# A change to a kernel

A Trainium2 kernel in raw Bass. Each change is traced through the code before it is run; then its result is given, and at the end why.

## The inputs

From the reference program:

~~~python
D_MODEL = 1024
BATCH = 1
SEQ = 512
DEPTH = 2
GRID_W = 64
CTX_LEN = 256
N_MIXERS = 2
D_FF = 4 * D_MODEL
N_MOD = 6
NORM_EPS = 1e-6
MLA_HEADS = 8
MLA_NOPE = 128
MLA_ROPE = 64
MLA_V = 128
MLA_Q_RANK = 384
MLA_KV_RANK = 256
ROPE_BASE = 10000.0
Q_BLOCK = 128
GLA_HEADS = 4
GLA_DK = D_MODEL // 2 // GLA_HEADS
GLA_DV = D_MODEL // GLA_HEADS
GLA_GATE_RANK = 16
GLA_TAU = 16.0
GLA_CHUNK = 64
N_MIXERS_2 = 4
DN_ALPHA = (2.0 * DEPTH) ** 0.25
DN_BETA = (8.0 * DEPTH) ** -0.25
LN_EPS = 1e-5
GDN_HEADS = 8
GDN_DK = D_MODEL // GDN_HEADS
GDN_DV = D_MODEL // GDN_HEADS
GDN_CONV = 4
GDN_CHUNK = 64
RET_HEADS = 4
RET_DK = D_MODEL // RET_HEADS
RET_DV = 2 * D_MODEL // RET_HEADS
RET_CHUNK = 128
RET_ROPE_BASE = 10000.0
GMLP_CHUNK = 128
GMLP_WIDTH = 2 * D_MODEL
GMLP_GROUPS = 8
SB_HEADS = 16
SB_DH = D_MODEL // SB_HEADS
SB_BLOCK = 128
FFN_HIDDEN = ((8 * D_MODEL // 3 + 255) // 256) * 256
FFN_CONV = 3
F32 = jnp.float32
_drawn_inputs = setup_inputs
def setup_inputs(seed=0):
    out = dict(first_inputs(seed))
    for name, value in second_inputs(seed + 1).items():
        if name != "x":
            out[name + "_2"] = value
    return out
def setup_inputs(seed=0):
    import zlib
    import numpy as np
    out = dict(_drawn_inputs(seed))
    spreads = {}
    factors = {'mla_g_q': 8.0,
     'mla_g_kv': 5.35,
     'gla_b_gate': 3.069,
     'gla_g_o': 51.139,
     'cond_b_2': 34.928,
     'ada_b_2': 4.539,
     'ffn_conv_b_2': 8.0,
     'gdn_norm_w_2': 21.352}
    for name, (base, spread) in spreads.items():
        noise = np.random.default_rng([zlib.crc32(name.encode()), seed]).standard_normal(out[name].shape)
        drawn = base * np.exp(spread * noise) if base else spread * noise
        out[name] = jnp.asarray(drawn.astype(out[name].dtype))
    for name, factor in factors.items():
        out[name] = (out[name] * factor).astype(out[name].dtype)
    return out
~~~

## The kernel

This version passes the check below. Parts that the changes do not touch are left out, as marked.

~~~python
import numpy as np
import concourse.bass as bass
from concourse import mybir
from contextlib import ExitStack
ACT = mybir.ActivationFunctionType
ALU = mybir.AluOpType
F32 = mybir.dt.float32
U32 = mybir.dt.uint32
XY = mybir.AxisListType.XY
P = 128
D = 1024
DB = D // P
CTX, SEQ = 256, 512
T = CTX + SEQ
HALF = T // 2
FF = 4096
FFB = FF // P
HID = 2816
HIDB = HID // P
MLA_H, NOPE, ROPE, Q_RANK, KV_RANK = 8, 128, 64, 384, 256
GLA_H, GLA_DV, GATE_RANK = 4, 256, 16
GDN_H = 8
RET_H, RET_DV = 4, 512
ALPHA = (2.0 * 2) ** 0.25
QT, KT = T // P, T // P
# ... lines 26 to 37 left out
]:
    VEC[_name] = (_rows // P, _rows % P, _n)
# ... lines 40 to 47 stand in the diff
    ("gdn_gate", 1, 0, 2), ("gdn_pair", 4, 4, 50), ("gdn_out", 1, 2, 8),
    ("ffn0_up", 11, 2, 2), ("ffn0_down", 4, 2, 2),
# ... lines 50 to 53 left out
_g = _u = 0
for _s, _n, _gi, _ui in STAGES:
# ... lines 56 to 61 stand in the diff
    ("h0", 8), ("cq", 3), ("ckv", 2), ("y0", 8), ("h0m", 8), ("y0m", 8),
    ("h1", 8), ("y1", 8), ("h1m", 8), ("y1m", 8),
# ... lines 64 to 67 left out
class Steps:
    def __init__(self, eng, sem):
        self.eng, self.sem, self.n, self.it, self.per, self.local = eng, sem, 0, None, 0, 0
    def did(self, ins):
        ins.then_inc(self.sem, 1)
        if self.it is None:
            self.n += 1
        else:
            self.local += 1
    def settle(self):
        v = self.n if self.it is None else self.it * self.per + (self.n + self.local)
        self.eng.wait_ge(self.sem, v)
    def enter(self, it, per):
        self.it, self.per, self.local = it, per, 0
    def leave(self, iterations):
        assert self.local == self.per, (self.local, self.per)
        self.n, self.it = self.n + iterations * self.per, None
def first_and_second_block(nc, A, out):
    ctx = ExitStack()
    with ctx:
        def sb(name, shape, dt=F32):
            return ctx.enter_context(nc.sbuf_tensor(name, shape, dt))
        def sem(name):
            return ctx.enter_context(nc.semaphore(name))
        xT = sb("xT", [P, DB, T])
        hT = sb("hT", [P, DB, T])
        arena = sb("arena", [P, FFB * T])
# ... lines 95 to 103 stand in the diff
        sq = sb("sq", [P, 2, T])
        rstd = sb("rstd", [P, T])
# ... lines 106 to 112 left out
        sc = ctx.enter_context(nc.psum_tensor("sc", [P, 2, 2, 512], F32))
# ... lines 114 to 131 left out
        hid2 = carve(HIDB, SEQ)
# ... lines 133 to 138 left out
        krope = carve(2, T)
# ... lines 140 to 202 left out
        r_v = carve(LT, RET_DV)
        r_gate = carve(4, SEQ)
# ... lines 205 to 210 stand in the diff
        lvl_mask = [tab[:, l * P:(l + 1) * P] for l in range(7)]
        causal, last_row, keep128 = tab[:, 896:1024], tab[:, 1024:1152], tab[:, 1152:1664]
        const_in = sem("const_in")
        x_in = sem("x_in")
        gate1_in, ab_in = sem("gate1_in"), sem("ab_in")
        tab_in, rtab_in = sem("tab_in"), sem("rtab_in")
        gate2_in = sem("gate2_in")
        out_done = sem("out_done")
        w_loaded = [sem(f"w_loaded{s}") for s in range(2)]
        w_used = sem("w_used")
        acc_ready = sem("acc_ready")
        acc_free = [sem(f"acc_free{s}") for s in range(2)]
# ... lines 223 to 230 stand in the diff
        n_mul, h_ready = sem("n_mul"), sem("h_ready")
        n_mean, n_cent = sem("n_mean"), sem("n_cent")
        lat_ready, krope_ready = sem("lat_ready"), sem("krope_ready")
        qrope_ready, s_ready = sem("qrope_ready"), sem("s_ready")
        p_max, p_exp, p_ready = sem("p_max"), sem("p_exp"), sem("p_ready")
        relu_free = sem("relu_free")
        gl_ready, gG_ready, gE_ready = sem("gl_ready"), sem("gG_ready"), sem("gE_ready")
        gk_ready, gsq_ready = sem("gk_ready"), sem("gsq_ready")
        g_done = sem("g_done")
        d_rows, d_cols, d_ga, d_gc = sem("d_rows"), sem("d_cols"), sem("d_ga"), sem("d_gc")
        d_masked, d_conv, d_silu = sem("d_masked"), sem("d_conv"), sem("d_silu")
        d_sq, d_std, d_norm, d_diff = sem("d_sq"), sem("d_std"), sem("d_norm"), sem("d_diff")
        d_exp, d_lt, d_lm, d_qe = sem("d_exp"), sem("d_lt"), sem("d_lm"), sem("d_qe")
        d_init, d_rr, d_done, d_glr = sem("d_init"), sem("d_rr"), sem("d_done"), sem("d_glr")
# ... lines 245 to 247 left out
        def unit(stage, j):
            return acc[:, (UNIT0[stage] + j) % 2]
# ... lines 250 to 261 left out
        def emptied(eng, stage, it, j):
            u = UNIT0[stage] + j
            eng.wait_ge(acc_free[u % 2], u // 2 + 1 + it * (UNITS[stage] // 2))
        def claim(eng, stage, it, j):
            u = UNIT0[stage] + j
            if u >= 2:
                eng.wait_ge(acc_free[u % 2], u // 2 + it * (UNITS[stage] // 2))
        def free(ins, stage, j):
            ins.then_inc(acc_free[(UNIT0[stage] + j) % 2], 1)
        def col(name, i):
            t, r, _ = VEC[name]
            return cols[:, t, r + i:r + i + 1]
        def vec(name, i, n):
            t, r, _ = VEC[name]
            return cols[:, t, r + i:r + i + n]
# ... lines 277 to 282 stand in the diff
        vec_sources = [
            ("ada_b", rows2(A["ada_b"])), ("c", rows2(A["c"])), ("c_ctx", rows(A["c_ctx"])), ("c_2", rows2(A["c_2"])),
# ... lines 285 to 295 left out
        def _(sp):
            def slot_free(stage, it, j):
                g = GROUP0[stage] + j
                if g >= 2:
                    sp.wait_ge(w_used, g + it * GROUPS[stage])
                return g % 2
            def load(stage, it, j, src, k, n):
                s = slot_free(stage, it, j)
                dst = wring[s][:, 0:k * n].rearrange("p (k n) -> p k n", k=k)
# ... lines 305 to 318 stand in the diff
                    for j in range(2 * its):
                        load(stage, 0, j, wv[:, :, j * n:(j + 1) * n], k, n)
                    return
# ... lines 322 to 336 stand in the diff
                sp.wait_ge(acc_ready, UNIT0["gla_head"] - UNITS["gla_head"] + 8 + it * UNITS["gla_head"])
                sp.dma_start(gate2[:, :, :], w2[:, :, bass.ds(it * P, P)]).then_inc(gate2_in, 16)
                load("gla_head", it, 0, gq[:, :, bass.ds(it * P, P)], DB, P)
                load("gla_head", it, 1, gk[:, :, bass.ds(it * P, P)], DB, P)
                load("gla_head", it, 2, gv[:, :, bass.ds(it * GLA_DV, GLA_DV)], DB, GLA_DV)
# ... lines 342 to 348 stand in the diff
                    load("gdn_pair", it, j, gi[:, :, bass.ds(it * 256 + j * D, 256)], DB, 256)
            in_columns("gdn_out", A["gdn_w_out_2"], 512, DB)
            def ffn(i):
                up = blocks(A["ffn_up_2"][i])
# ... lines 353 to 359 stand in the diff
                load("ret_head", it, 0, ri[:, :, bass.ds(it * 256, 256)], DB, 256)
                load("ret_head", it, 1, ri[:, :, bass.ds(it * 256 + D, 256)], DB, 256)
# ... lines 362 to 367 left out
            for t in range(LT):
                sp.wait_ge(o_moved, t + 1)
                sp.dma_start(out[0, t * P:(t + 1) * P, :], o_tok[:, t, :]).then_inc(out_done, 16)
            sp.wait_ge(out_done, 16 * LT)
        @block.tensor
        def _(pe):
            def group(stage, it, j, k, n):
                s = loaded(pe, stage, it, j)
                begun[0] = True
                return wring[s][:, 0:k * n].rearrange("p (k n) -> p k n", k=k)
            begun = [False]
            def mm(o, lhsT, rhs, start, stop):
                ins = pe.matmul(o, lhsT, rhs, start=start, stop=stop)
                if begun[0]:
                    ins.then_inc(w_used, 1)
                    begun[0] = False
                return ins
            def linear(u, w, m, x, n, nk, rows=P, at=0):
                for k in range(nk):
                    if n == T:
                        for h in range(2):
                            last = mm(u[at:at + rows, h, 0:HALF], w[:, k, m:m + rows],
                                      x(k)[:, h * HALF:(h + 1) * HALF], k == 0, k == nk - 1)
                    else:
                        last = mm(u[at:at + rows, 0, 0:n], w[:, k, m:m + rows], x(k), k == 0, k == nk - 1)
                return last
            def square_sum(name, n):
                _, b0, nb = NORMS[name]
                for b in range(nb):
                    pe.wait_ge(n_sq, b0 + b + 1)
                    s = sq[:, (b0 + b) % 2]
                    if n == T:
                        for h in range(2):
                            last = pe.matmul(sc[:, 0, h, 0:HALF], ones, s[:, h * HALF:(h + 1) * HALF],
                                             start=b == 0, stop=b == nb - 1)
                    else:
                        last = pe.matmul(sc[:, 0, 0, 0:n], ones, s[:, 0:n], start=b == 0, stop=b == nb - 1)
                    last.then_inc(n_used, 1)
# ... lines 406 to 418 left out
            for b in range(DB):
                if b >= 2:
                    pe.wait_ge(x_moved, b - 1)
                for t in range(QT):
# ... lines 423 to 451 stand in the diff
                if j == 3:
                    w = group("mla_in", 0, 1, DB, KV_RANK + ROPE)
# ... lines 454 to 457 left out
            pe.wait_ge(tab_in, 16)
# ... lines 459 to 465 left out
                      stop=True).then_inc(acc_ready, 1)
# ... lines 467 to 473 stand in the diff
                for j, m in ((0, 0), (1, 192)):
                    claim(pe, S, it, j)
                    linear(unit(S, j), wq, m, lambda k: cq[:, k, :], T, 3).then_inc(acc_ready, 1)
                claim(pe, S, it, 2)
                linear(unit(S, 2), wq, 128, lambda k: cq[:, k, :], T, 3, rows=64)
                linear(unit(S, 2), wq, 320, lambda k: cq[:, k, :], T, 3, rows=64, at=64).then_inc(acc_ready, 1)
                wkv = group(S, it, 1, 2, 512)
                for j, m in ((3, 0), (4, 256)):
                    claim(pe, S, it, j)
                    linear(unit(S, j), wkv, m, lambda k: ckv[:, k, :], T, 2).then_inc(acc_ready, 1)
                wv = wkv.rearrange("p k (h s n) -> p k h s n", h=2, s=2)
# ... lines 485 to 507 left out
                def weigh(n):
                    e, t = n // QT, n % QT
                    nk = 2 if t < 2 else KT
                    pe.wait_ge(p_ready, it * 12 + n + 1)
                    claim(pe, S, it, 10 + 2 * n)
                    for k in range(nk):
                        last = pe.transpose(flat(unit(S, 10 + 2 * n))[:, k * P:(k + 1) * P],
                                            prob[:, n % 2, k * P:(k + 1) * P], ident)
                    last.then_inc(acc_ready, 1)
                    emptied(pe, S, it, 10 + 2 * n)
                    claim(pe, S, it, 11 + 2 * n)
                    for k in range(nk):
                        last = pe.matmul(unit(S, 11 + 2 * n)[:, 0, 0:P], vtok[:, k, e * P:(e + 1) * P],
                                         probT[:, n % 2, k * P:(k + 1) * P], start=k == 0, stop=k == nk - 1)
                    last.then_inc(acc_ready, 1)
                scores(0)
# ... lines 524 to 529 stand in the diff
                    if j % per == 0:
                        w = group(stage, 0, j // per, nk, per * P)
                    claim(pe, stage, 0, j)
                    linear(unit(stage, j), w, (j % per) * P, x, n, nk).then_inc(acc_ready, 1)
# ... lines 534 to 540 stand in the diff
                            w = group(up, it, j // 4, DB, 512)
# ... lines 542 to 552 stand in the diff
            mlp(0, T, all_h, lambda k: hid[:, k, :])
# ... lines 554 to 563 left out
            with pe.Fori(0, GLA_H) as it:
# ... lines 565 to 611 left out
                for d in range(2):
                    u = unit(S, 14)[:, d, :]
                    for t in range(LT):
                        a, b = t * P, t * P + 64
                        pe.matmul(u[:, a:a + P], g_kt[:, d, a:a + P], g_qt[:, d, a:a + P], start=True, stop=True)
                        src, dst = (a, b) if d == 0 else (b, a)
# ... lines 618 to 746 left out
                last.then_inc(acc_ready, 1)
# ... lines 748 to 754 stand in the diff
                        claim(pe, up, it, j)
                        for b in range(2):
                            for k in range(DB):
# ... lines 758 to 768 stand in the diff
            ffn(0)
# ... lines 770 to 844 left out
        def _(act):
# ... lines 846 to 860 left out
            def affine(l, q, n, mul0):
                for b in range(DB):
                    act.wait_ge(n_mul, mul0 + b + 1)
                    if n == T:
                        f(hT[:, b, 0:CTX], hT[:, b, 0:CTX], ACT.Identity, scale=dcol[:, l, q, b, 1:2],
                          bias=mod[:, l, 24 * (q // 2) + b, 1:2])
                    f(hT[:, b, CTX:T], hT[:, b, CTX:T], ACT.Identity, scale=dcol[:, l, q, b, 0:1],
                      bias=mod[:, l, 24 * (q // 2) + b, 0:1]).then_inc(h_ready, 1)
            def modulate(l, q, x0):
                for b in range(DB):
                    act.wait_ge(x_ready, x0 + b + 1)
                    f(hT[:, b, CTX:T], xT[:, b, CTX:T], ACT.Identity, scale=dcol[:, l, q, b, 0:1],
                      bias=mod[:, l, 24 * (q // 2) + b, 0:1]).then_inc(h_ready, 1)
            def layer_norm_out(l, i, mul0):
                for b in range(DB):
                    act.wait_ge(n_mul, mul0 + b + 1)
                    f(xT[:, b, CTX:T], xT[:, b, CTX:T], ACT.Identity, scale=col("ln_g_2", (2 * l + i) * DB + b),
                      bias=col("ln_b_2", (2 * l + i) * DB + b)).then_inc(x_ready, 1)
# ... lines 879 to 882 left out
            def const(dst, src, s):
                act.dma_start(dst, src).then_inc(s, 16)
# ... lines 885 to 898 left out
            f(cs[:, :, 1], vec("c_ctx", 0, DB), ACT.Silu).then_inc(c_ready, 1)
# ... lines 900 to 910 stand in the diff
            deviation("h0", T, D)
            act.wait_ge(mod_ready, 1)
# ... lines 913 to 928 left out
            def mlp(i, n):
                up = f"mlp{i}_up"
                with act.Fori(0, 4) as it:
                    for j in range(8):
# ... lines 933 to 935 left out
                        if n == T:
                            ins = f(halves(relu[:, j % 2, :]), u[:, :, 0:HALF], ACT.Relu)
# ... lines 938 to 958 stand in the diff
                st.enter(it, 4)
# ... lines 960 to 963 left out
                act.wait_ge(g_done, it * 1 + 1)
# ... lines 965 to 985 left out
                free(f(rstd[:, 0:SEQ], unit(S, 17)[:, 0, :], ACT.Sqrt, scale=1.0 / GLA_DV, bias=eps[:, 0:1]), S, 17)
# ... lines 987 to 999 stand in the diff
            finished(act, "gdn_gate", 0, 1)
# ... lines 1001 to 1006 left out
            f(sq[0:GDN_H, 0, 0:SEQ], sq[0:GDN_H, 0, 0:SEQ], ACT.Ln, bias=1.0).then_inc(d_ga, 1)
# ... lines 1008 to 1055 left out
            def ffn(i):
                up = f"ffn{i}_up"
                with act.Fori(0, HIDB // 2) as it:
                    finished(act, up, it, 0)
                    act.wait_ge(f_conv, it * 1 + (HIDB // 2 * i + i + 1))
                    free(f(gpad[:, :, 2:SEQ + 2], unit(up, 0), ACT.Copy), up, 0)
                    act.wait_ge(f_conv, it * 1 + (HIDB // 2 * i + i + 2))
                    f(gsilu, gconv, ACT.Silu).then_inc(f_silu, 1)
            layer_norm("gdn_out", "ln0", 0, 0, 32, 32)
            modulate(2, 2, 32)
# ... lines 1066 to 1071 stand in the diff
                finished(act, S, it, 0)
                free(f(r_raw[:, 0], unit(S, 0), ACT.Copy), S, 0)
# ... lines 1074 to 1092 left out
        def _(dve):
            st = Steps(dve, dve_step)
            tt, ts, stt, cp = dve.tensor_tensor, dve.tensor_scalar, dve.scalar_tensor_tensor, dve.tensor_copy
            MUL, ADD, SUB, MIN, MAX = ALU.mult, ALU.add, ALU.subtract, ALU.min, ALU.max
# ... lines 1097 to 1105 left out
            def residual(name, n, l, q):
# ... lines 1107 to 1110 left out
                for b in range(DB):
                    if n == T:
                        stt(xT[:, b, 0:CTX], hT[:, b, 0:CTX], dcol[:, l, q, b, 1:2], xT[:, b, 0:CTX], MUL, ADD)
                    stt(xT[:, b, CTX:T], hT[:, b, CTX:T], dcol[:, l, q, b, 0:1], xT[:, b, CTX:T],
                        MUL, ADD).then_inc(x_ready, 1)
            dve.memset(eps[:, 0:1], 1e-6).then_inc(relu_free, 1)
            dve.memset(eps[:, 1:2], 1e-5 / ALPHA ** 2).then_inc(relu_free, 1)
            dve.wait_ge(vec_turned, 1)
            for t in range(VEC_TILES):
                n = vec_rows[t]
# ... lines 1121 to 1144 stand in the diff
            finished(dve, "mla_in", 0, 5)
            free(cp(halves(kraw[0:64]), unit("mla_in", 5)[0:64, :, 0:HALF]), "mla_in", 5)
            finished(dve, "mla_rope", 0, 0)
            free(cp(halves(qraw), unit("mla_rope", 0)[:, :, 0:HALF]), "mla_rope", 0)
            finished(dve, "mla_rope", 0, 1)
# ... lines 1150 to 1156 stand in the diff
                h = slice(64 * e, 64 * e + 64)
                cp(krope[h, e, 0:CTX], qraw[h, 0:CTX])
                last = tt(krope[h, e, CTX:T], qr[h, CTX:T], ktmp[h, :], ADD)
            last.then_inc(krope_ready, 1)
            for name, x, nb, g in (("cq", cq, 3, "mla_g_q"), ("ckv", ckv, 2, "mla_g_kv")):
                reciprocal_of(name, T)
                for b in range(nb):
                    stt(x[:, b, :], x[:, b, :], col(g, b), rstd[:, :], MUL, MUL).then_inc(lat_ready, 1)
            S = "mla_pair"
            scale = (NOPE + ROPE) ** -0.5
            with dve.Fori(0, MLA_H // 2) as it:
# ... lines 1168 to 1185 left out
                for n in range(2 * QT + 1):
                    e, t, s = n // QT, n % QT, n % 2
                    if n < 2 * QT:
# ... lines 1189 to 1192 left out
                        ts(small[:, s, 1:2], small[:, s, 0:1], -scale, None, MUL).then_inc(p_max, 1)
                    if n:
                        nk = 2 if (n - 1) % QT < 2 else KT
# ... lines 1196 to 1198 left out
                    if n < 2 * QT:
# ... lines 1200 to 1202 left out
                        st.settle()
                        ts(prob[:, s, 0:w], prob[:, s, 0:w], small[:, s, 3:4], None, MUL).then_inc(p_ready, 1)
                    if n:
                        m, u = n - 1, 11 + 2 * (n - 1)
                        finished(dve, S, it, u)
# ... lines 1208 to 1213 stand in the diff
                    if n == T:
                        ins = cp(halves(hT[:, j, :]), unit(stage, j)[:, :, 0:HALF])
# ... lines 1216 to 1218 left out
            def mlp(i, n):
                up, down = f"mlp{i}_up", f"mlp{i}_down"
                with dve.Fori(0, 4) as it:
                    for j in range(8):
# ... lines 1223 to 1230 stand in the diff
                                     unit(down, j)[:, :, 0:HALF])
# ... lines 1232 to 1237 stand in the diff
            mlp(0, T)
            residual("y0m", T, 0, 3)
# ... lines 1240 to 1243 left out
            dve.memset(g_AT[:, :, :], 0.0).then_inc(g_done, 1)
            dve.wait_ge(g_done, 1)
            dve.wait_ge(tab_in, 32)
# ... lines 1247 to 1355 left out
            with dve.Fori(0, GDN_H // 2) as it:
# ... lines 1357 to 1458 left out
                st.did(stt(d_o, d_o, col("gdn_norm_w", 0), d_Y, MUL, MUL))
# ... lines 1460 to 1476 stand in the diff
                    stt(xT[:, b, CTX:T], sc[:, 0, 1, :], -1.0 / D, xT[:, b, CTX:T], MUL, ADD).then_inc(n_cent, 1)
# ... lines 1478 to 1480 left out
            def ffn(i):
                up = f"ffn{i}_up"
                dve.memset(gpad[:, :, 0:2], 0.0).then_inc(f_conv, 1)
                with dve.Fori(0, HIDB // 2) as it:
# ... lines 1485 to 1502 left out
                    dve.wait_ge(f_silu, it * 1 + (HIDB // 2 * i + 1))
                    finished(dve, up, it, 1)
                    free(tt(hid2[:, bass.ds(it * 2, 2), :], gsilu, unit(up, 1), MUL), up, 1)
                st.leave(HIDB // 2)
# ... lines 1507 to 1513 stand in the diff
            tcos, tsin = r_tab[:, 0, :], r_tab[:, 1, :]
# ... lines 1515 to 1589 left out
    last = np.zeros((P, P), f)
# ... lines 1591 to 1607 left out
def kernel(**inputs):
# ... lines 1609 to 1615 left out
    arrays, A = {}, {}
    for name, a in given.items():
        arrays[f"in_{name}"] = a
        A[name] = nc.dram_tensor(f"in_{name}", a.shape, _mybir.dt.from_np(a.dtype), kind="ExternalInput").ap()
# ... lines 1620 to 1623 left out
~~~

## The check

Each version is built for the chip and then run in the instruction-level simulator with its race detector on. The run must end, and the outputs must be finite and agree with the reference within bounds. A version can fail by a data race, a semaphore race, a deadlock, NaN or inf, wrong values, a read of memory that it has not written, or a refusal by the build. The simulator fills memory that was never written with NaN and refuses most reads of bytes that still belong to an earlier tile. The race detector takes semaphore waits and drains, with what follows from them, as order. Queue order serves between TensorE's matmuls and transposes, except in the row-tile case below; on another engine it does not order a compute instruction's write after an earlier compute instruction's read, whatever the distance. It also counts as data races, when nothing orders them, two engines on one PSUM bank and 32-partition quadrant, reads included; two matmuls from different row tiles of one tiling mode into one bank and quadrant; and two Pool instructions in which different Q7 cores both read or both write the same 16 partitions, the cores being counted from each operand's start partition. A wait on an engine's compute instruction covers its earlier compute instructions. Most reads of SBUF or PSUM bytes last written under another tensor's name are refused, padding included.

## Change 1, to the kernel above

~~~diff
--- before.py
+++ after.py
@@ -40,8 +40,8 @@
     _rows += _n
 VEC_TILES = _rows // P
 STAGES = [
-    ("cond", 1, 2, 0), ("ada0", 6, 2, 0), ("ada1", 6, 2, 0), ("ada2", 6, 2, 0), ("ada3", 6, 2, 0),
-    ("mla_in", 1, 2, 6), ("mla_rope", 1, 0, 2), ("mla_pair", 4, 2, 34), ("mla_out", 1, 2, 8),
+    ("ada", 1, 4, 0),
+    ("mla_in", 1, 2, 6), ("mla_rope", 1, 0, 2), ("mla_pair", 4, 6, 34), ("mla_out", 1, 2, 8),
     ("mlp0_up", 4, 2, 8), ("mlp0_down", 4, 2, 2),
     ("gla_gate", 1, 0, 2), ("gla_head", 4, 4, 18), ("gla_out", 1, 2, 8),
     ("mlp1_up", 4, 2, 8), ("mlp1_down", 4, 2, 2),
@@ -56,6 +56,12 @@
     GROUP0[_s], UNIT0[_s], GROUPS[_s], UNITS[_s] = _g, _u, _gi, _ui
     _g, _u = _g + _n * _gi, _u + _n * _ui
     assert _gi % 2 == 0 and _ui % 2 == 0
+MOD_W = 256
+MOD_Q = DB // 2
+MOD_CHUNKS = 6 * D // MOD_W
+MOD_IT, MOD_UNIT = MOD_CHUNKS // 4, MOD_CHUNKS // 8
+MOD_AT = 512 - 96
+COND_AT = MOD_AT - DB
 NORMS = {}
 _b = 0
 for _k, (_s, _n) in enumerate([
@@ -95,9 +101,9 @@
         wring = [sb(f"wring{s}", [P, 4096]) for s in range(2)]
         base_tab = sb("base_tab", [P, 2 * P])
         ident, ones = base_tab[:, 0:P], base_tab[:, P:2 * P]
-        tab = sb("tab", [P, 1664])
+        tab = sb("tab", [P, 2048])
         cols = sb("cols", [P, VEC_TILES, P])
-        cs = sb("cs", [P, DB, 4])
+        cs = sb("cs", [P, DB, 3])
         mod = sb("mod", [P, 4, 48, 2])
         dcol = sb("dcol", [P, 4, 4, DB, 2])
         eps = sb("eps", [P, 2])
@@ -205,6 +211,9 @@
         r_s = carve(LT, SEQ)
         r_o = carve(4, SEQ)
         r_out = carve(16, SEQ)
+        mod_w = tab[:, 0:1024].rearrange("p (s k n) -> p s k n", s=2, k=2)
+        mod_acc = tab[:, 1024:2048].rearrange("p (s v n) -> p s v n", s=2, v=2)
+        mod_psum = sc[:, 1, 1, :]
         rot2, dup, rotdup = tab[:, 0:P], tab[0:64, P:2 * P], tab[0:64, 2 * P:3 * P]
         rcos, rsin = tab[:, 384:384 + SEQ], tab[:, 896:896 + SEQ]
         keep64, tri_fb = tab[:, 0:T], tab[:, T:T + 2 * P]
@@ -223,8 +232,11 @@
         dve_step, act_step = sem("dve_step"), sem("act_step")
         vec_turned, cols_ready = sem("vec_turned"), sem("cols_ready")
         x_turned, x_moved = sem("x_turned"), sem("x_moved")
-        c_ready, cond_done, e_ready = sem("c_ready"), sem("cond_done"), sem("e_ready")
+        c_ready, e_ready = sem("c_ready"), sem("e_ready")
         ada_done, mod_ready = sem("ada_done"), sem("mod_ready")
+        mod_loaded = [sem(f"mod_loaded{s}") for s in range(2)]
+        mod_used = [sem(f"mod_used{s}") for s in range(2)]
+        mod_summed = sem("mod_summed")
         x_ready = sem("x_ready")
         n_sq, n_used = sem("n_sq"), sem("n_used")
         n_std = sem("n_std")
@@ -277,6 +289,8 @@
         def dyncol(name, i):
             t, r, _ = VEC[name]
             return cols[:, t, bass.ds(i + r, 1)]
+        def piece(phase, it, i, q, by=1):
+            return by * ((MOD_CHUNKS * phase + i) * (MOD_Q // 2) + q // 2 + 1) + it * (by * MOD_IT * MOD_Q // 2)
         rows = lambda a: a.rearrange("(r p) -> r p", p=P)
         rows2 = lambda a: a.rearrange("l (r p) -> (l r) p", p=P)
         rows3 = lambda a: a.rearrange("l i (r p) -> (l i r) p", p=P)
@@ -305,14 +319,9 @@
                 sp.dma_start(dst, src).then_inc(w_loaded[s], 16)
             def blocks(w):
                 return w.rearrange("(k p) n -> p k n", p=P)
-            cw = blocks(A["cond_w_2"])
-            for j in range(2):
-                load("cond", 0, j, cw[:, :, j * 512:(j + 1) * 512], DB, 512)
-            for l in range(4):
-                aw = blocks(A["ada_w" if l < 2 else "ada_w_2"][l % 2])
-                with sp.Fori(0, 6) as it:
-                    for j in range(2):
-                        load(f"ada{l}", it, j, aw[:, :, bass.ds(it * 1024 + j * 512, 512)], DB, 512)
+            aw = [blocks(A["ada_w" if l < 2 else "ada_w_2"][l % 2]) for l in range(4)]
+            for j in range(4):
+                load("ada", 0, j, aw[0][:, :, j * 512:(j + 1) * 512], DB, 512)
             def in_columns(stage, w, n, k):
                 wv, its = blocks(w), w.shape[1] // n // 2
                 if dict((s, i) for s, i, _, _ in STAGES)[stage] == 1:
@@ -322,15 +331,32 @@
                 with sp.Fori(0, its) as it:
                     for j in range(2):
                         load(stage, it, j, wv[:, :, bass.ds(it * (2 * n) + j * n, n)], k, n)
+            def down(stage, w, k, phase=None):
+                wv = blocks(w)
+                with sp.Fori(0, 4) as it:
+                    for j in range(2):
+                        load(stage, it, j, wv[:, :, bass.ds(it * (2 * P) + j * P, P)], k, P)
+                        if phase is None:
+                            continue
+                        for i in range(j * MOD_UNIT, (j + 1) * MOD_UNIT):
+                            for q in range(MOD_Q):
+                                sp.wait_ge(mod_used[q % 2], piece(phase, it, i, q))
+                                sp.dma_start(mod_w[:, q % 2], aw[phase + 1][:, 2 * q:2 * q + 2, bass.ds(
+                                    it * (MOD_IT * MOD_W) + i * MOD_W, MOD_W)]).then_inc(mod_loaded[q % 2], 16)
             load("mla_in", 0, 0, blocks(A["mla_w_dq"][0]), DB, Q_RANK)
             load("mla_in", 0, 1, blocks(A["mla_w_dkv"][0]), DB, KV_RANK + ROPE)
+            cw = blocks(A["cond_w_2"])
             uq, ukv = blocks(A["mla_w_uq"][0]), blocks(A["mla_w_ukv"][0])
             with sp.Fori(0, MLA_H // 2) as it:
                 load("mla_pair", it, 0, uq[:, :, bass.ds(it * 384, 384)], 3, 384)
                 load("mla_pair", it, 1, ukv[:, :, bass.ds(it * 512, 512)], 2, 512)
+                for j in range(2):
+                    load("mla_pair", it, 2 + j, aw[0][:, :, bass.ds(it * 1024 + 2 * D + j * 512, 512)], DB, 512)
+                for j in range(2):
+                    load("mla_pair", it, 4 + j, cw[:, :, bass.ds(it * 256 + j * P, P)], DB, P)
             in_columns("mla_out", A["mla_w_o"][0], 512, DB)
             in_columns("mlp0_up", A["mlp_w1"][0], 512, DB)
-            in_columns("mlp0_down", A["mlp_w2"][0], P, FFB)
+            down("mlp0_down", A["mlp_w2"][0], FFB, 0)
             gq, gk, gv, gr = (blocks(A[n][0]) for n in ("gla_w_q", "gla_w_k", "gla_w_v", "gla_w_r"))
             w2 = A["gla_w_gate2"][0].rearrange("d r n -> r d n")
             with sp.Fori(0, GLA_H) as it:
@@ -342,7 +368,8 @@
                 load("gla_head", it, 3, gr[:, :, bass.ds(it * GLA_DV, GLA_DV)], DB, GLA_DV)
             in_columns("gla_out", A["gla_w_o"][0], 512, DB)
             in_columns("mlp1_up", A["mlp_w1"][1], 512, DB)
-            in_columns("mlp1_down", A["mlp_w2"][1], P, FFB)
+            sp.wait_ge(g_done, GLA_H + 1)
+            down("mlp1_down", A["mlp_w2"][1], FFB, 1)
             gi = blocks(A["gdn_w_in_2"])
             with sp.Fori(0, GDN_H // 2) as it:
                 for j in range(4):
@@ -353,7 +380,9 @@
                 with sp.Fori(0, HIDB // 2) as it:
                     for j in range(2):
                         load(f"ffn{i}_up", it, j, up[:, :, bass.ds(it * 256 + j * HID, 256)], DB, 256)
-                in_columns(f"ffn{i}_down", A["ffn_down_2"][i], P, HIDB)
+                if i == 0:
+                    sp.wait_ge(d_done, GDN_H // 2 + 1)
+                down(f"ffn{i}_down", A["ffn_down_2"][i], HIDB, 2 if i == 0 else None)
             ffn(0)
             ri = blocks(A["ret_w_in_2"])
             with sp.Fori(0, RET_H) as it:
@@ -423,29 +452,42 @@
                     last = pe.transpose(flat(sc[:, b % 2])[:, t * P:(t + 1) * P],
                                         x_tok[:, t, b * P:(b + 1) * P], ident)
                 last.then_inc(x_turned, 1)
+            square_sum("h0", T)
             pe.wait_ge(c_ready, 1)
-            pe.wait_ge(x_moved, DB)
-            for j in range(2):
-                w = group("cond", 0, j, DB, 512)
+            def modulation(w, m, o, x):
+                for k in range(DB):
+                    last = mm(o, w[:, k, m * P:(m + 1) * P], x(k), k == 0, k == DB - 1)
+                return last
+            for j in range(4):
+                w = group("ada", 0, j, DB, 512)
                 for m in range(4):
-                    for k in range(DB):
-                        last = mm(sc[:, 1, 0, 4 * j + m:4 * j + m + 1], w[:, k, m * P:(m + 1) * P],
-                                  vec("c_2", k, 1), k == 0, k == DB - 1)
-            last.then_inc(cond_done, 1)
-            for l in range(4):
-                if l == 2:
-                    pe.wait_ge(e_ready, 1)
-                first = 2 * (l // 2)
-                with pe.Fori(0, 6) as it:
+                    c = MOD_AT + (4 * j + m) * 2
+                    last = modulation(w, m, mod_psum[:, c:c + 2], lambda k: cs[:, k, 0:2])
+            last.then_inc(ada_done, 1)
+            def mod_sum(phase, it, i, nv):
+                pe.wait_ge(mod_used[1], piece(phase, it, i, MOD_Q - 1) + 1)
+                for b in range(MOD_W // P):
+                    for v in range(nv):
+                        c = MOD_AT + (i * (MOD_W // P) + b) * nv + v
+                        last = pe.matmul(mod_psum[:, bass.ds(it * (MOD_IT * MOD_W // P * nv) + c, 1)],
+                                         mod_acc[:, i % 2, v, b * P:(b + 1) * P], ones[:, 0:1], start=True, stop=True)
+                last.then_inc(mod_summed, 1)
+            def down(stage, n, h, nk, phase=None, nv=1):
+                with pe.Fori(0, 4) as it:
                     for j in range(2):
-                        w = group(f"ada{l}", it, j, DB, 512)
-                        for m in range(4):
-                            for k in range(DB):
-                                last = mm(sc[:, 1, 1, bass.ds(it * 16 + (l * 96 + (4 * j + m) * 2), 2)],
-                                          w[:, k, m * P:(m + 1) * P], cs[:, k, first:first + 2],
-                                          k == 0, k == DB - 1)
-                    last.then_inc(ada_done, 1)
-            square_sum("h0", T)
+                        w = group(stage, it, j, nk, P)
+                        claim(pe, stage, it, j)
+                        for k in range(nk):
+                            if n == T:
+                                for s in range(2):
+                                    last = mm(unit(stage, j)[:, s, 0:HALF], w[:, k, :], h(k)[:, s * HALF:(s + 1) * HALF],
+                                              k == 0, k == nk - 1)
+                            else:
+                                last = mm(unit(stage, j)[:, 0, 0:n], w[:, k, :], h(k), k == 0, k == nk - 1)
+                            if phase is not None and (k + 1) % (nk // MOD_UNIT) == 0 and k + 1 < nk:
+                                i = (k + 1) // (nk // MOD_UNIT) - 1
+                                mod_sum(phase, it, j * MOD_UNIT + i, nv)
+                        last.then_inc(acc_ready, 1)
             pe.wait_ge(h_ready, 8)
             w = group("mla_in", 0, 0, DB, Q_RANK)
             for j in range(6):
@@ -467,7 +509,7 @@
             square_sum("cq", T)
             square_sum("ckv", T)
             pe.wait_ge(lat_ready, 5)
-            pe.wait_ge(krope_ready, 1)
+            pe.wait_ge(krope_ready, 2)
             S = "mla_pair"
             with pe.Fori(0, MLA_H // 2) as it:
                 wq = group(S, it, 0, 3, 384)
@@ -524,6 +566,17 @@
                 for n in range(2 * QT):
                     if n + 1 < 2 * QT:
                         scores(n + 1)
+                    if n < 8:
+                        if n % 4 == 0:
+                            w = group(S, it, 2 + n // 4, DB, 512)
+                        last = modulation(w, n % 4, mod_psum[:, bass.ds(it * 16 + (MOD_AT + 32 + 2 * n), 2)],
+                                          lambda k: cs[:, k, 0:2])
+                    elif n < 10:
+                        w = group(S, it, 4 + n - 8, DB, P)
+                        last = modulation(w, 0, mod_psum[:, bass.ds(it * 2 + (COND_AT + n - 8), 1)],
+                                          lambda k: vec("c_2", k, 1))
+                        if n == 9:
+                            last.then_inc(ada_done, 1)
                     weigh(n)
             def out_proj(stage, x, n, nk, per):
                 for j in range(8):
@@ -534,7 +587,7 @@
             emptied(pe, "mla_pair", 3, 33)
             out_proj("mla_out", lambda k: attn[:, k, :], T, DB, 4)
             def mlp(i, n, x, h):
-                up, down = f"mlp{i}_up", f"mlp{i}_down"
+                up = f"mlp{i}_up"
                 with pe.Fori(0, 4) as it:
                     for j in range(8):
                         if j % 4 == 0:
@@ -542,11 +595,10 @@
                         claim(pe, up, it, j)
                         linear(unit(up, j), w, (j % 4) * P, x, n, DB).then_inc(acc_ready, 1)
                 pe.wait_ge(relu_free, 32 * (i + 1) + 2)
-                with pe.Fori(0, 4) as it:
-                    for j in range(2):
-                        w = group(down, it, j, FFB, P)
-                        claim(pe, down, it, j)
-                        linear(unit(down, j), w, 0, h, n, FFB).then_inc(acc_ready, 1)
+                if i == 0:
+                    pe.wait_ge(mod_ready, 2)
+                    pe.wait_ge(e_ready, 1)
+                down(f"mlp{i}_down", n, h, FFB, i, 2 - i)
             square_sum("y0", T)
             square_sum("h0m", T)
             pe.wait_ge(h_ready, 16)
@@ -748,7 +800,7 @@
             pe.wait_ge(d_done, GDN_H // 2 + 1)
             out_proj("gdn_out", lambda k: d_out[:, k, :], SEQ, DB, 4)
             def ffn(i):
-                up, down = f"ffn{i}_up", f"ffn{i}_down"
+                up = f"ffn{i}_up"
                 with pe.Fori(0, HIDB // 2) as it:
                     for j in range(2):
                         w = group(up, it, j, DB, 256)
@@ -758,11 +810,7 @@
                                 last = mm(unit(up, j)[:, b, :], w[:, k, b * P:(b + 1) * P], seq_h(k), k == 0, k == DB - 1)
                         last.then_inc(acc_ready, 1)
                 emptied(pe, up, HIDB // 2 - 1, 1)
-                with pe.Fori(0, 4) as it:
-                    for j in range(2):
-                        w = group(down, it, j, HIDB, P)
-                        claim(pe, down, it, j)
-                        linear(unit(down, j), w, 0, lambda k: hid2[:, k, :], SEQ, HIDB).then_inc(acc_ready, 1)
+                down(f"ffn{i}_down", SEQ, lambda k: hid2[:, k, :], HIDB, 2 if i == 0 else None)
             mean_sum("gdn_out")
             square_sum("ln0", SEQ)
             pe.wait_ge(h_ready, 48)
@@ -900,11 +948,6 @@
             for b in range(DB):
                 act.wait_ge(x_turned, b + 1)
                 f(xT[:, b, :], flat(sc[:, b % 2])[:, 0:T], ACT.Copy).then_inc(x_moved, 1)
-            act.wait_ge(cond_done, 1)
-            for i in (2, 3):
-                for k in range(DB):
-                    last = f(cs[:, k, i:i + 1], sc[:, 1, 0, k:k + 1], ACT.Silu, bias=col("cond_b", k))
-            last.then_inc(e_ready, 1)
             act.wait_ge(relu_free, 2)
             act.wait_ge(x_moved, DB)
             squares("h0", lambda b: xT[:, b, :], T)
@@ -938,21 +981,28 @@
                         else:
                             ins = f(relu[:, j % 2, 0:n], u[:, 0, 0:n], ACT.Relu)
                         free(ins, up, j)
+            act.wait_ge(ada_done, 5)
+            for k in range(DB):
+                last = f(cs[:, k, 2:3], mod_psum[:, COND_AT + k:COND_AT + k + 1], ACT.Silu, bias=col("cond_b", k))
+            last.then_inc(e_ready, 1)
             y_all = lambda b: hT[:, b, :]
             y_seq = lambda b: hT[:, b, CTX:T]
             x_all = lambda b: xT[:, b, :]
             x_seq = lambda b: xT[:, b, CTX:T]
             squares("y0", y_all, T, y_at("mla_out"))
             deviation("y0", T, D)
-            const(tab[:, 0:1024], A["tab_gla"], tab_in)
             squares("h0m", x_all, T, x_at(0))
             deviation("h0m", T, D)
+            act.wait_ge(mod_ready, 2)
             affine(0, 2, T, 8)
             mlp(0, T)
             squares("y0m", y_all, T, y_at("mlp0_down"))
             deviation("y0m", T, D)
+            act.wait_ge(mod_summed, 2 + MOD_CHUNKS)
+            const(tab[:, 0:1024], A["tab_gla"], tab_in)
             squares("h1", x_all, T, x_at(8))
             deviation("h1", T, D)
+            act.wait_ge(mod_ready, 3)
             affine(1, 0, T, 16)
             S = "gla_head"
             with act.Fori(0, GLA_H) as it:
@@ -987,13 +1037,15 @@
             st.leave(GLA_H)
             squares("y1", y_seq, SEQ, y_at("gla_out"))
             deviation("y1", SEQ, D)
-            const(tab[:, 0:1664], A["tab_gdn"], tab_in)
             squares("h1m", x_seq, SEQ, x_at(16))
             deviation("h1m", SEQ, D)
             affine(1, 2, SEQ, 24)
             mlp(1, SEQ)
             squares("y1m", y_seq, SEQ, y_at("mlp1_down"))
             deviation("y1m", SEQ, D)
+            act.wait_ge(mod_summed, 2 + 2 * MOD_CHUNKS)
+            const(tab[:, 0:1664], A["tab_gdn"], tab_in)
+            act.wait_ge(mod_ready, 4)
             modulate(2, 0, 24)
             act.wait_ge(ab_in, 48)
             f(a_dt[:, 2:3], a_dt[:, 0:1], ACT.Exp).then_inc(d_ga, 1)
@@ -1066,6 +1118,7 @@
             ffn(0)
             layer_norm("ffn0_down", "ln0f", 0, 1, 40, 40)
             const(r_tab[:, :, :], A["tab_ret"].rearrange("p (a n) -> p a n", a=6), rtab_in)
+            act.wait_ge(mod_ready, 5)
             modulate(3, 0, 40)
             S = "ret_head"
             with act.Fori(0, RET_H) as it:
@@ -1121,24 +1174,46 @@
                 last = cp(cols[:, t, 0:n], flat(acc[:, 0])[:, t * P:t * P + n])
             last.then_inc(cols_ready, 1)
             dve.wait_ge(cols_ready, 1)
-            dve.wait_ge(ada_done, 24)
-            for l in range(4):
-                for v in range(2):
-                    b = vec("ada_b" if l < 2 else "ada_b_2", 48 * (l % 2), 48)
-                    st.did(tt(mod[:, l, :, v], sc[:, 1, 1, 96 * l:96 * (l + 1)].rearrange("p (i v) -> p i v", v=2)[:, :, v],
-                              b, ADD))
-            st.settle()
-            for l in range(4):
+            def modulation(l, i0, i1, nv):
+                o = mod_psum[:, MOD_AT:MOD_AT + 48 * nv].rearrange("p (i v) -> p i v", v=nv)[:, i0 * DB:i1 * DB]
+                for v in range(nv):
+                    b = vec("ada_b" if l < 2 else "ada_b_2", 48 * (l % 2) + i0 * DB, (i1 - i0) * DB)
+                    st.did(tt(mod[:, l, i0 * DB:i1 * DB, v], o[:, :, v], b, ADD))
+                st.settle()
                 for q, (m, plus) in enumerate(((1, 1.0), (2, 0.0), (4, 1.0), (5, 0.0))):
-                    for v in range(2):
+                    if not i0 <= m < i1:
+                        continue
+                    for v in range(nv):
                         src = mod[:, l, m * DB:(m + 1) * DB, v]
                         if l < 2:
-                            st.did(stt(dcol[:, l, q, :, v], src, plus, vec("norm_g", (4 * l + q) * DB, DB), ADD, MUL))
+                            last = stt(dcol[:, l, q, :, v], src, plus, vec("norm_g", (4 * l + q) * DB, DB), ADD, MUL)
                         else:
-                            st.did(ts(dcol[:, l, q, :, v], src, 1.0, 1.0 if plus else 1.0 / ALPHA, ADD, MUL))
-            st.settle()
-            dve.memset(krope[:, :, :], 0.0).then_inc(mod_ready, 1)
+                            last = ts(dcol[:, l, q, :, v], src, 1.0, 1.0 if plus else 1.0 / ALPHA, ADD, MUL)
+                last.then_inc(mod_ready, 1)
+            def mod_chunk(phase, it, i, vs):
+                dve.wait_ge(mod_summed, MOD_CHUNKS * phase + i + 1 + it * MOD_IT)
+                for q in range(MOD_Q):
+                    s = q % 2
+                    dve.wait_ge(mod_loaded[s], piece(phase, it, i, q, 16))
+                    for kk in range(2):
+                        k = 2 * q + kk
+                        for j, v in enumerate(vs):
+                            a, w = mod_acc[:, i % 2, j, :], mod_w[:, s, kk, :]
+                            if k == 0:
+                                ins = ts(a, w, cs[:, k, v:v + 1], None, MUL)
+                            else:
+                                ins = stt(a, w, cs[:, k, v:v + 1], a, MUL, ADD)
+                            if kk == 1 and j == len(vs) - 1:
+                                ins.then_inc(mod_used[s], 1)
+                            else:
+                                st.did(ins)
+                        st.settle()
+                    dve.wait_ge(mod_used[s], piece(phase, it, i, q) + 1)
             normed("h0", T)
+            dve.memset(krope[:, :, :], 0.0).then_inc(krope_ready, 1)
+            dve.wait_ge(krope_ready, 1)
+            dve.wait_ge(ada_done, 1)
+            modulation(0, 0, 2, 2)
             for j in range(5):
                 finished(dve, "mla_in", 0, j)
                 free(cp(halves(cq[:, j, :] if j < 3 else ckv[:, j - 3, :]), unit("mla_in", j)[:, :, 0:HALF]), "mla_in", j)
@@ -1150,7 +1225,6 @@
             free(tt(ktmp, unit("mla_rope", 1)[:, 0, :], rsin, MUL), "mla_rope", 1)
             emptied(dve, "mla_rope", 0, 0)
             emptied(dve, "mla_rope", 0, 1)
-            dve.wait_ge(mod_ready, 1)
             st.did(tt(qr[:, CTX:T], qraw[:, CTX:T], rcos, MUL))
             st.settle()
             for e in range(2):
@@ -1208,6 +1282,12 @@
                         free(cp(attn[:, bass.ds(it * 2 + m // QT, 1), (m % QT) * P:(m % QT) * P + P],
                                 unit(S, u)[:, 0:1, 0:P]), S, u)
             st.leave(MLA_H // 2)
+            dve.wait_ge(ada_done, 5)
+            modulation(0, 2, 6, 2)
+            dve.wait_ge(mod_ready, 2)
+            for s in range(2):
+                dve.memset(mod_w[:, s, 0, 0:1], 0.0).then_inc(mod_used[s], 1)
+                dve.memset(mod_acc[:, s, 0, 0:1], 0.0).then_inc(mod_summed, 1)
             def out_y(stage, n):
                 for j in range(8):
                     finished(dve, stage, 0, j)
@@ -1223,8 +1303,12 @@
                         emptied(dve, up, it, j)
                         r = relu[:, j % 2:j % 2 + 1, 0:n]
                         tt(hid[:, bass.ds(it * 8 + j, 1), 0:n], r, r, MUL).then_inc(relu_free, 1)
+                dve.wait_ge(e_ready, 1)
                 with dve.Fori(0, 4) as it:
+                    st.enter(it, 6 * (12, 4)[i])
                     for j in range(2):
+                        for c in range(j * MOD_UNIT, (j + 1) * MOD_UNIT):
+                            mod_chunk(i, it, c, ((0, 1), (2,))[i])
                         finished(dve, down, it, j)
                         if n == T:
                             ins = cp(hT[:, bass.ds(it * 2 + j, 1), :].rearrange("p a (h n) -> p (a h) n", h=2),
@@ -1232,6 +1316,10 @@
                         else:
                             ins = cp(hT[:, bass.ds(it * 2 + j, 1), CTX:T], unit(down, j)[:, 0:1, :])
                         free(ins, down, j)
+                st.leave(4)
+                dve.wait_ge(mod_summed, 2 + MOD_CHUNKS * (i + 1))
+                modulation(i + 1, 0, 6, 2 - i)
+                dve.wait_ge(mod_ready, 3 + i)
             out_y("mla_out", T)
             residual("y0", T, 0, 1)
             normed("h0m", T)
@@ -1460,17 +1548,26 @@
                 st.settle()
                 tt(d_out[:, bass.ds(it * 2, 2), :], d_o, d_z, MUL).then_inc(d_done, 1)
             st.leave(GDN_H // 2)
-            def add_residual(stage, l, q, loop):
+            def add_residual(stage, l, q, loop, phase=None):
                 if not loop:
                     for j in range(8):
                         finished(dve, stage, 0, j)
                         free(stt(xT[:, j, CTX:T], unit(stage, j)[:, 0, :], dcol[:, l, q, j, 0:1], xT[:, j, CTX:T], MUL, ADD), stage, j)
                     return
                 with dve.Fori(0, 4) as it:
+                    st.enter(it, 6 * 4 if phase else 0)
                     for j in range(2):
+                        if phase:
+                            for c in range(j * MOD_UNIT, (j + 1) * MOD_UNIT):
+                                mod_chunk(phase, it, c, (2,))
                         finished(dve, stage, it, j)
                         x = xT[:, bass.ds(it * 2 + j, 1), CTX:T]
                         free(stt(x, unit(stage, j)[:, 0:1, :], dcol[:, l, q, bass.ds(it * 2 + j, 1), 0], x, MUL, ADD), stage, j)
+                st.leave(4)
+                if phase:
+                    dve.wait_ge(mod_summed, 2 + MOD_CHUNKS * (phase + 1))
+                    modulation(phase + 1, 0, 6, 1)
+                    dve.wait_ge(mod_ready, 3 + phase)
             def layer_norm(name, i):
                 dve.wait_ge(n_mean, i + 1)
                 for b in range(DB):
@@ -1507,7 +1604,7 @@
             add_residual("gdn_out", 2, 1, False)
             layer_norm("ln0", 0)
             ffn(0)
-            add_residual("ffn0_down", 2, 3, True)
+            add_residual("ffn0_down", 2, 3, True, 2)
             layer_norm("ln0f", 1)
             dve.memset(gpad[:, :, 0:2], 0.0).then_inc(r_done, 1)
             dve.wait_ge(rtab_in, 16)
~~~

### Trace

1. Hunks in order.
 - STAGES: cond and ada0-3 are replaced by "ada" (4 groups); mla_pair goes from 2 to 6 groups.
 - New constants: MOD_CHUNKS 24, MOD_IT 6, MOD_UNIT 3, MOD_Q 4, MOD_AT 416, COND_AT 408.
 - tab grows to 2048 columns; cs shrinks to 3.
 - Views: mod_w = tab 0:1024, mod_acc = tab 1024:2048, mod_psum = `sc[:, 1, 1, :]`, which is one PSUM bank.
 - Semaphores: cond_done goes; mod_loaded, mod_used and mod_summed come.
 - Sync queue: ada 0-3, extra pair loads, `down` with streamed modulation weights, waits on g_done and d_done.
 - TensorE: square_sum("h0") moves ahead of ada; modulation matmuls run inside mla_pair; mod_sum runs inside `down`.
 - ScalarE: the cond Silu moves after the pair loop; the table loads move; waits on mod_ready are added.
 - VectorE: `modulation`, `mod_chunk`, the krope memset moved, the seeding memsets, and the Steps counts.

2. Group parity and constants. "ada" has 4 groups and mla_pair 6, both even, so the slot `g % 2` is the same on every trip. 6*1024/256 = 24 chunks, 6 a trip, 3 a unit. The asserts on even counts hold.

3. Steps counts. `mod_chunk` with vs (0, 1) issues 2*2 = 4 instructions per q, one of which goes to mod_used, so 3 count. Over 4 q that is 12, and over 6 chunks 72 = 6*12. With vs (2,) it is 1*4*6 = 24 = 6*4. With no phase, `st.enter(it, 0)` meets local 0. All three satisfy the assert in `leave`.

4. Chunk handshake. Seeds: each mod_used[s] is 1 and mod_summed is 2.
 - Phase 0, it 0, i 0, q 0: the load waits `piece` = 0 + 0 + 1 = 1, which the seed meets. VectorE waits mod_loaded[0] >= 16 and raises mod_used[0] to 2. q 2 waits for 2.
 - i 1, q 0: (1*2 + 0 + 1) = 3, after two uses plus the seed.
 - mod_sum for i 0 waits mod_used[1] >= 2 + 1 = 3, which is the seed plus q 1 and q 3.
 - VectorE on chunk i waits mod_summed >= i + 1 + 6*it, which is the seeds plus i - 1 sums, so chunk i - 2 has been read from its mod_acc half.
 - Last chunk of phase 0: it 3, i 5 gives 24, and the end wait of 26 is the seeds plus 24.
 - Does TensorE skip a piece? 32 // 3 = 10, so sums fall at k+1 = 10, 20, 30. 22 // 3 = 7 gives 7, 14, 21. Three a unit in both cases; no deadlock is found here.

5. PSUM columns of the streamed sums. With nv 2 the column is 416 + (2i + b)*2 + v + 24*it; the last is 416 + 22 + 1 + 72 = 511. With nv 1 the last is 416 + 11 + 36 = 463. Within the bank.

6. Removed wait. `pe.wait_ge(x_moved, DB)` is gone from before ada, and the x transposes of odd b occupy both banks of `sc[:, 1]`, which ScalarE reads. Could ada's matmuls meet that read? square_sum("h0") now precedes them and waits n_sq for all eight squares. ScalarE issues those only after `act.wait_ge(x_moved, DB)`. That orders the reads before ada.

7. ada_done. One increment after "ada", then one at n == 9 on each of four trips, so 5. `modulation(0, 0, 2, 2)` waits for 1; its columns 416:448 come from 16 blocks of 2. Trip it, n writes 448 + 16*it + 2n, with last pair 510:512. Cond fills 408:416. The addresses match.

8. Who touches the bank of mod_psum after the pair loop? ScalarE, past its pair-loop work:
 `act.wait_ge(ada_done, 5)`, then eight `f(cs[:, k, 2:3], mod_psum[:, COND_AT + k:...], ACT.Silu, ...)`, then e_ready.
 VectorE, after `st.leave(MLA_H // 2)`:
 `dve.wait_ge(ada_done, 5)`, then `modulation(0, 2, 6, 2)`, whose `tt(mod[...], o[:, :, v], b, ADD)` reads mod_psum 416:512.
 Both read `sc[:, 1, 1]` on all 128 partitions, in disjoint columns of one bank.
 Is there an order between them? ScalarE's reads raise e_ready, which VectorE waits for only in `mlp`, later. VectorE raises mod_ready to 2 afterwards, and ScalarE's `act.wait_ge(mod_ready, 2)` stands just before `affine(0, 2, T, 8)`, after the Silus. Both are released by the same TensorE increment, and neither waits for the other. VectorE finishes its last attn copies before reading, while ScalarE may read earlier, but that is timing only. The Trainium skill's PSUM page says a ScalarE read with a VectorE read on one bank and quadrant raises PSUM_COLLISION even in disjoint columns; the check counts reads too. This stays open on every schedule: a data race.

9. The same bank inside the pair loop. At n = 2 TensorE runs scores(3), then eight matmuls into mod_psum, with only the weight wait in `group` between. The body of `scores` is left out. However, mod_psum is placed at column 408 and above, beyond a 384-wide half, and a full row is 768 columns, so odd scores very likely use both banks of `sc[:, 1]`. If so, VectorE's maximum for n = 3 waits only for s_ready of scores(3), and its bank is written by modulation(2) with no order. The next acc_ready arrives only in weigh(2). A second race, probably earlier in the run, but it rests on unseen lines.

10. Remaining places. krope: the memset raises krope_ready to 1, VectorE waits for it, the final rope add raises it to 2, and TensorE waits for 2. Tables: tab_gla is loaded after mod_summed 26, so no sum still reads mod_acc and every mod_w use precedes it through mod_used. mod_w is fully loaded before each read, and chunk k = 0 writes mod_acc before it is read. In phase 0, cs column 2 is not used; phase 1 comes after e_ready. `mod_w`, `mod_acc` and the table names are all views of tab, so among them no other tensor's bytes are read.

11. Forecast. Counts, slots and addresses close. Step 8 is fully visible and holds on every schedule; step 9 very likely adds the same kind of fault earlier. Both are unordered accesses of two engines to one PSUM bank, so a data race is expected to be reported first.

Verdict before the run: it fails with a data race (chance of passing: 4 in 100).

### Result

The version failed with a data race.

~~~text
PsumBankConflict: PSUM bank conflict (core 0): DVE READ(sc) and the earlier PE WRITE(sc) both use PSUM bank 7, partitions 0-31, and nothing orders them: the earlier instruction is PE instruction #397 and engine DVE is only synchronized with PE instructions through #389.
Prior Instruction I-1514 :  PE Matmult out=[dt.float32@sc_set:R[PE_tmp_1505][[2048, 128], [1, 2]]] in=[dt.float32@cs_set+21:[[24, 128], [1, 2]], dt.float32@wring0_set+3840:[[4096, 128], [1, 128]]] start_tensor_calc=False stop_tensor_calc=True tile_size=(128, 128) tile_position=(0, 0) 
Current Instruction I-6037 : DVE TensorReduce wait:S[s_ready]>=R[DVE_tmp_6034] out=[dt.float32@arena_set+22020:[[24576, 128], [1, 1]]] in=[dt.float32@sc_set+1024:[[2048, 128], [512, 2], [1, 384]]] op=AluOpType.max axis=AxisListType.XY  update:S[dve_step]++1
~~~

## Trying a fix

Step 9 found it: PE #397 is the last modulation matmul at n = 2; the DVE maximum of scores(3) is synchronized only through #389. Bank 7 is free after weigh(n) for odd n, so the matmuls belong there. Step 8's pair needs an e_ready wait.

~~~diff
--- before.py
+++ after.py
@@ -567,16 +567,17 @@
                     if n + 1 < 2 * QT:
                         scores(n + 1)
-                    if n < 8:
-                        if n % 4 == 0:
-                            w = group(S, it, 2 + n // 4, DB, 512)
-                        last = modulation(w, n % 4, mod_psum[:, bass.ds(it * 16 + (MOD_AT + 32 + 2 * n), 2)],
-                                          lambda k: cs[:, k, 0:2])
-                    elif n < 10:
-                        w = group(S, it, 4 + n - 8, DB, P)
-                        last = modulation(w, 0, mod_psum[:, bass.ds(it * 2 + (COND_AT + n - 8), 1)],
-                                          lambda k: vec("c_2", k, 1))
-                        if n == 9:
-                            last.then_inc(ada_done, 1)
                     weigh(n)
+                    for c in (n - 1, n) if n % 2 else ():
+                        if c < 8:
+                            if c % 4 == 0:
+                                w = group(S, it, 2 + c // 4, DB, 512)
+                            last = modulation(w, c % 4, mod_psum[:, bass.ds(it * 16 + (MOD_AT + 32 + 2 * c), 2)],
+                                              lambda k: cs[:, k, 0:2])
+                        elif c < 10:
+                            w = group(S, it, 4 + c - 8, DB, P)
+                            last = modulation(w, 0, mod_psum[:, bass.ds(it * 2 + (COND_AT + c - 8), 1)],
+                                              lambda k: vec("c_2", k, 1))
+                            if c == 9:
+                                last.then_inc(ada_done, 1)
             def out_proj(stage, x, n, nk, per):
                 for j in range(8):
@@ -1284,4 +1285,5 @@
             st.leave(MLA_H // 2)
             dve.wait_ge(ada_done, 5)
+            dve.wait_ge(e_ready, 1)
             modulation(0, 2, 6, 2)
             dve.wait_ge(mod_ready, 2)
~~~

For odd n, weigh(n) has waited for p_ready, so the reads of scores(n) are over and scores(n + 1) lies in the other half of sc; scores(n + 2) follows in queue order before its readers. All ten groups keep their order and counts. ScalarE needs only ada_done for e_ready, so the added wait closes no cycle. The main risk is a fault in the streamed phases or in left-out lines that this one hid. Chance of passing: 77 in 100.

The patched version passed the check.

The run confirms that the program ends, with no race found and values within bounds; it was not run on a chip. The patch cures the fault. It gives up the modulation matmuls' place between `scores(n + 1)` and `weigh(n)`: they now stand in pairs after `weigh(n)` for odd n. That `p_ready` covers ScalarE's reads, and the half that `scores` uses, rest on left-out lines. No run tested the `e_ready` hunk alone.

## Why change 1 failed

The deciding rule is in the check and the Trainium skill's PSUM page: two engines on one bank and 32-partition quadrant, when nothing orders them, conflict whatever the columns, reads included.

In the starting kernel the modulation came before the pair loop, and VectorE waited `dve.wait_ge(ada_done, 24)`.

A chip could be harmed, where the two accesses overlap in time: the PSUM page reports PSUM_COLLISION and wrong data for a TensorE write against a VectorE read, even at disjoint columns.

The trace in hindsight. The forecast was right. Step 9 decided it; it rested on the left-out body of `scores`, and the message settles that doubt.

Step 9 is false in "with only the weight wait in `group` between": `if n % 4 == 0` calls `group` at n = 0 and 4 of the modulation columns, so at n = 2 no wait is printed there at all.

Step 8 is false in "reads mod_psum 416:512": `modulation(0, 2, 6, 2)` slices `[:, i0*DB:i1*DB]`, blocks 16 to 47 of two columns each, so it reads columns 448:512. The bank is the same, so the conclusion stands.

Step 8's race, ScalarE's Silu reads against VectorE's `modulation(0, 2, 6, 2)` reads of one bank, follows from the printed lines, but no run reported it. The patched version orders it: VectorE waits for e_ready, which the last Silu raises.

To carry over. When matmuls are moved into a loop and given spare columns of a PSUM tensor already in use there, check by bank and 32-partition quadrant, not by column, which other engines read or write there, and whether a wait orders each of those accesses before or after the new matmuls.
